# A change to a kernel

A Trainium2 kernel in raw Bass. Each change is traced through the code before it is run; then its result is given, and at the end why.

## The inputs

From the reference program:

~~~python
D_MODEL = 1024
BATCH = 1
SEQ = 256
DEPTH = 2
GRID_W = 64
CTX_LEN = 256
CHUNK = 64
GLA_HEADS = 4
GLA_DK = 64
GLA_DV = 128
GLA_GATE_RANK = 16
GLA_GATE_TAU = 16.0
ATT_Q_HEADS = 8
ATT_KV_HEADS = 2
ATT_HEAD_DIM = 64
ATT_GROUP = ATT_Q_HEADS // ATT_KV_HEADS
ROPE_AXIS_DIM = ATT_HEAD_DIM // 2
ROPE_THETA = 10000.0
Q_BLOCK = 128
HGRN_HEADS = 8
HGRN_DF = 128
HGRN_DV = D_MODEL // HGRN_HEADS
D_FF = ((8 * D_MODEL + 3 * 256 - 1) // (3 * 256)) * 256
EVEN_SIZES = (GLA_HEADS * GLA_DK, GLA_HEADS * GLA_DK, GLA_HEADS * GLA_DV, GLA_HEADS * GLA_DV, 2 * GLA_GATE_RANK,
              ATT_Q_HEADS * ATT_HEAD_DIM, ATT_KV_HEADS * ATT_HEAD_DIM, ATT_KV_HEADS * ATT_HEAD_DIM)
ODD_SIZES = (HGRN_HEADS * HGRN_DF,) * 3 + (HGRN_HEADS * HGRN_DV,) * 2
EVEN_MIX = GLA_HEADS * GLA_DV + ATT_Q_HEADS * ATT_HEAD_DIM
ODD_MIX = HGRN_HEADS * HGRN_DV
N_HEADS = 16
N_KV_HEADS = 4
HEAD_DIM = D_MODEL // N_HEADS
GROUP = N_HEADS // N_KV_HEADS
ROT_DIM = HEAD_DIM // 4
TOP_K = 2
def setup_inputs(seed=0):
    out = dict(first_inputs(seed))
    for name, value in second_inputs(seed + 1).items():
        if name != "x":
            out[name + "_2"] = value
    return out
def setup_inputs(seed=0):
    import zlib
    import numpy as np
    out = dict(_drawn_inputs(seed))
    spreads = {}
    factors = {'gla_b_gate': 4.051,
     'gla_out_norm': 10.73,
     'att_q_norm': 8.0,
     'att_k_norm': 8.0,
     'hgrn_lower_bounds': 7.287,
     'hgrn_out_norm': 14.629,
     'sinks_2': 8.0,
     'norm_post_mix': 3.277,
     'norm_pre_ffn': 2.768,
     'norm_post_ffn': 3.286}
    for name, (base, spread) in spreads.items():
        noise = np.random.default_rng([zlib.crc32(name.encode()), seed]).standard_normal(out[name].shape)
        drawn = base * np.exp(spread * noise) if base else spread * noise
        out[name] = jnp.asarray(drawn.astype(out[name].dtype))
    for name, factor in factors.items():
        out[name] = (out[name] * factor).astype(out[name].dtype)
    return out
~~~

## The kernel

This version passes the check below. Parts that the changes do not touch are left out, as marked.

~~~python
from contextlib import ExitStack
import numpy as np
import concourse.bass as bass
from concourse import mybir
F32 = mybir.dt.float32
I32 = mybir.dt.int32
U32 = mybir.dt.uint32
ALU = mybir.AluOpType
ACT = mybir.ActivationFunctionType
AX = mybir.AxisListType
P = 128
D = 1024
KD = D // P
# ... lines 14 to 17 left out
SLOTS = 3
# ... lines 19 to 23 left out
ATT_D = 64
# ... lines 25 to 27 left out
C_SEL = C_ONES + P
# ... lines 29 to 39 left out
def constants():
# ... lines 41 to 71 left out
    inv = theta ** (-np.arange(0, axis, 2, dtype=np.float32) / axis)
# ... lines 73 to 83 left out
class Signal:
    def __init__(self, handle, owner):
        self.handle, self.owner, self.base = handle, owner, START
    def at(self, n):
        return self.base + n
    def passed(self, n):
        self.base += n
class Chain:
    def __init__(self, handle):
        self.handle, self.base, self.n, self.extra, self.per = handle, 0, 0, 0, 0
    def link(self, eng, ins):
        self.n += 1
        ins.then_inc(self.handle, 1)
        eng.wait_ge(self.handle, self.base + self.n + self.extra)
# ... lines 98 to 103 left out
class Ring:
    def __init__(self, loaded, free):
        self.loaded, self.free, self.pos = loaded, free, 0
    def slot(self, j):
        return (self.pos + j) % SLOTS
    def round(self, j):
        return (self.pos + j) // SLOTS
def program(nc, a, out):
# ... lines 112 to 127 left out
    ring_free = [signal(f"ring_free{s}", "tensor") for s in range(SLOTS)]
    ring = Ring(ring_loaded, ring_free)
    loads = {q: [[sem(f"loads_{q}{k}"), 0] for k in range(5)] for q in ("act", "pool")}
    act_chain, dve_chain, pool_chain = Chain(sem("act_chain")), Chain(sem("dve_chain")), Chain(sem("pool_chain"))
    loads_ready = signal("loads_ready", "gpsimd")
# ... lines 133 to 143 left out
    sel = lambda r, n: const[0:n, C_SEL + r * P:C_SEL + (r + 1) * P]
# ... lines 145 to 149 left out
    def load(eng, queue, *pairs):
        for n in range(0, len(pairs), 5):
            under_way = list(zip(loads[queue], pairs[n:n + 5]))
            for s, (dst, src) in under_way:
                s[1] += 16
                eng.dma_start(dst, src).then_inc(s[0], 16)
            for s, _ in under_way:
                eng.wait_ge(s[0], s[1])
    waited = {e: sem(f"waited_{e}") for e in ("tensor", "scalar", "gpsimd")}
    def settle(eng):
        eng.sem_inc(waited["tensor" if eng is nc.tensor else "scalar" if eng is nc.scalar else "gpsimd"], 1)
    def meet():
        for e in met:
            met[e][1] += 1
        def body(name):
            def _(eng):
                eng.drain().then_inc(met[name][0], 1)
                for other in met:
                    if other != name:
                        eng.wait_ge(met[other][0], met[other][1])
# ... lines 170 to 176 left out
    def stream(sp, j, src, turn=0):
        rows, width = src.shape[1], src.shape[2]
        sp.wait_ge(ring_free[ring.slot(j)].handle, START + ring.round(j) + turn)
        sp.dma_start(slot_view(j, rows, width), src).then_inc(ring_loaded[ring.slot(j)], 16)
    def await_item(pe, j, turn=0):
        pe.wait_ge(ring_loaded[ring.slot(j)], 16 * (ring.round(j) + 1) + 16 * turn)
    def free_item(j):
        nc.tensor.drain().then_inc(ring_free[ring.slot(j)].handle, 1)
# ... lines 185 to 188 left out
    def start():
        with ExitStack() as cx:
# ... lines 191 to 193 left out
            def counters(owner):
                def _(eng):
                    for s in signals:
                        if s.owner == owner:
                            eng.sem_inc(s.handle, START)
# ... lines 199 to 223 left out
    def modulate(layer):
        items = 6
        with ExitStack() as cx:
# ... lines 227 to 261 left out
            def _(pool):
# ... lines 263 to 267 left out
                pool.sem_inc(loads_ready.handle, 1)
            @block.vector
            def _(dve):
                dve.wait_ge(loads_ready.handle, loads_ready.at(1))
                per = items + 4
                with dve.Fori(0, 2) as site:
                    dve_chain.enter(site, per)
                    dve.wait_ge(S["mod_cols"].handle, S["mod_cols"].at(0) + site)
                    for q in range(items):
# ... lines 277 to 284 left out
                        nc.vector.sem_inc(S["mod_taken"].handle, 1)
# ... lines 286 to 289 left out
                        if q == 3:
                            nc.vector.sem_inc(S["mod_rows"].handle, 1)
# ... lines 292 to 369 left out
    def turn(src, tiles, parts=KD):
# ... lines 371 to 391 left out
    def linear(w, tiles, take, cuts, parts=KD, turns=None):
        with ExitStack() as cx:
# ... lines 394 to 402 left out
            def _(pe):
                for n, (j, t, lo, hi, o) in enumerate(groups):
                    if n == 0 or groups[n - 1][0] != j:
                        await_item(pe, j, turns["tensor"] * CHUNKS2 if turns else 0)
# ... lines 407 to 478 left out
    class Hidden:
        def __init__(self, cx, width):
# ... lines 481 to 486 left out
            self.ps_u = pb(cx, "ps_ffn_up", [P, 2, 512])
            self.ps_t = pb(cx, "ps_ffn_turn", [P, 8, P])
# ... lines 489 to 494 stand in the diff
                for k in range(KD):
                    mm = nc.tensor.matmul(ps[:, h, 0:hw], act_tile(k, t), view[:, k, h * hw:(h + 1) * hw],
                                          start=k == 0, stop=k == KD - 1)
            mm.then_inc(ready.handle, 1)
        def pe_gate(pe, n, view, t):
            product(pe, H.ps_g, n, view, t, S["ffn_silu"], S["ffn_gate"])
        def pe_up(pe, n, view, t):
            product(pe, H.ps_u, n, view, t, S["ffn_hidden"], S["ffn_up"])
        def pe_turn(pe, n):
            pe.wait_ge(S["ffn_hidden"].handle, S["ffn_hidden"].at(1) + n)
            pe.wait_ge(S["ffn_turned_taken"].handle, S["ffn_turned_taken"].at(0) + n)
            settle(pe)
            for i, (o, m) in enumerate(H.parts):
                mm = nc.tensor.transpose(H.ps_t[0:m, i, :], H.hid[:, o:o + m], ident)
            mm.then_inc(S["ffn_turned"].handle, 1)
        def pe_down(pe, n, view):
            pe.wait_ge(S["ffn_turned_taken"].handle, S["ffn_turned_taken"].at(1) + n)
            pe.wait_ge(S["ffn_added"].handle, S["ffn_added"].at(0) + n)
            for h in range(2):
                for i, (o, m) in enumerate(H.parts):
# ... lines 515 to 522 stand in the diff
        def act_turned(act, n):
            act.wait_ge(S["ffn_turned"].handle, S["ffn_turned"].at(1) + n)
            act.wait_ge(S["ffn_down"].handle, S["ffn_down"].at(0) + n)
            full = H.width // P
            last = nc.scalar.activation(H.hidT[:, 0:full, :], H.ps_t[:, 0:full, :], ACT.Copy)
            if H.width % P:
# ... lines 529 to 543 stand in the diff
    def down_view(j, width):
        return ring_buf[:, ring.slot(j), 0:(width + P - 1) // P * D].rearrange("p (k n) -> p k n", n=D)
    def stream_down(sp, j, w, row, width, turn=0):
        full, rest = width // P, width % P
        view = down_view(j, width)
        sp.wait_ge(ring_free[ring.slot(j)].handle, START + ring.round(j) + turn)
        h = ring_loaded[ring.slot(j)]
        if rest:
            sp.dma_start(view[0:rest, full, :], w[bass.ds(row + full * P, rest), :]).then_inc(down_rest, 16)
        sp.dma_start(view[:, 0:full, :], w[bass.ds(row, full * P), :].rearrange("(k p) n -> p k n", p=P))\
# ... lines 554 to 556 left out
    def feed_forward(w_gate, w_up, w_down, width, tiles, Y):
# ... lines 558 to 561 left out
        with ExitStack() as cx:
            H = Hidden(cx, width)
            S = s_ffn
            add = lambda y, ps: nc.vector.tensor_tensor(y, y, ps, ALU.add)
            pe_gate, pe_up, pe_turn, pe_down, act_silu, act_turned, dve_hidden, dve_add = ffn_steps(
# ... lines 567 to 601 left out
            def _(pe):
# ... lines 603 to 606 left out
                def chunk(c, last):
# ... lines 608 to 630 left out
                    free_item(2)
                with pe.Fori(0, chunks - 1) as c:
                    chunk(c, False)
                chunk(chunks - 1, True)
            for s in S.values():
                s.passed(chunks * nt)
            if rest:
                down_rest_count[0] += chunks
# ... lines 639 to 645 stand in the diff
    class Recurrence:
        def __init__(self, cx, width, scale, room=None):
            self.width, self.scale = width, scale
# ... lines 649 to 652 left out
            self.decay = ring_buf[0:K, ring.slot(0), KD * 512:KD * 512 + 2 * NL * P]\
# ... lines 654 to 656 left out
            if room is None:
# ... lines 658 to 669 left out
        def tables(self):
            return ((self.sums[:, :, :, :].rearrange("p d l n -> p (d l n)"), a["table"][:, C_SUM:C_REST]),
                    (self.rest[:, :, :].rearrange("p d n -> p (d n)"), a["table"][:, C_REST:C_MASK]),
                    (self.mask[:, :, :, :].rearrange("p d l n -> p (d l n)"), a["table"][:, C_MASK:C_GRID]))
    def recurrence(R, units, first, last, operands, o_acc, start_units=None):
        S, K = s_rec, R.width
# ... lines 676 to 695 left out
        def pe_out(pe, u, i):
# ... lines 697 to 708 left out
            mm.then_inc(S["rec_out"].handle, 1)
# ... lines 710 to 716 left out
        def dve_q(dve, u, i):
# ... lines 718 to 720 left out
            dve.wait_ge(S["rec_out"].handle, S["rec_out"].at(-1) + u)
# ... lines 722 to 736 left out
        def dve_mask(dve, u, i):
            d, t = units[i]
            dve.wait_ge(S["rec_scores"].handle, S["rec_scores"].at(1) + u)
            dve.wait_ge(S["rec_out"].handle, S["rec_out"].at(0) + u)
            nc.vector.tensor_tensor(R.masked[:, :, :], R.ps_scores[:, :, :], R.mask[:, d, :, :], ALU.mult)\
                .then_inc(S["rec_masked"].handle, 1)
        def dve_state(dve, u, i):
            d, t = units[i]
            dve.wait_ge(S["rec_out"].handle, S["rec_out"].at(1) + u)
# ... lines 746 to 783 left out
    GH, GK, GV, RANK = 4, 64, 128, 16
    O_Q, O_K, O_V, O_G, O_Z = 0, 256, 512, 1024, 1536
    O_AQ, O_AK, O_AV, O_END = 1568, 2080, 2208, 2336
# ... lines 787 to 789 left out
    def gla_gates(A, g):
        with ExitStack() as cx:
# ... lines 792 to 800 left out
            def _(pool):
                load(pool, "pool", (w[:, :, :], a["gla_w_gate"][0].rearrange("d r n -> r d n")),
                     (b[:, :, :], a["gla_b_gate"][0:1]))
                pool.sem_inc(loads_ready.handle, 1)
            @block.tensor
            def _(pe):
# ... lines 807 to 812 left out
                pe.wait_ge(loads_ready.handle, loads_ready.at(1))
# ... lines 814 to 846 left out
    def gla_heads(A, g):
        with ExitStack() as cx:
            R = Recurrence(cx, GK, 1.0 / 16.0, hT[:, :, :].rearrange("p k n -> p (k n)"))
            qs = hT[:, KD - 1, 256:512].rearrange("p (t n) -> p t n", t=4)
            vs = A[:, :, O_AK:O_AV]
            o = A[:, :, O_AV:O_END]
            ks = sb(cx, "gla_k", [P, 4, GK])
            gs = sb(cx, "gla_g", [P, 4, 2, GK])
# ... lines 855 to 858 left out
            gain = sb(cx, "gla_gain", [P, GV])
            S = s_rec
            units = [(0, 0), (1, 1), (0, 1), (1, 0), (0, 2), (1, 3), (0, 3), (1, 2)]
            tensor, scalar, gpsimd, vector = recurrence(
                R, units, first=(0, 1), last=(6, 7),
                operands=lambda d, t: (gs[:, t, d, :], ks[:, t, :], vs[:, t, :], qT[:, t, :], kT[:, t, :]),
# ... lines 865 to 867 left out
            def _(pool):
                load(pool, "pool", *R.tables(), (gain[:, :], a["gla_out_norm"][0:1, :].partition_broadcast(P)))
# ... lines 870 to 882 stand in the diff
                    link_g(nc.gpsimd.tensor_scalar(rstd[:, :], rstd[:, :], 1.0 / GV, EPS_RMS, ALU.mult, ALU.add))
                    nc.gpsimd.tensor_tensor(rstd[:, :], rstd[:, :], half_power.to_broadcast([P, 4]), ALU.pow)\
# ... lines 885 to 887 left out
            def _(pe):
                pe.wait_ge(loads_ready.handle, loads_ready.at(1))
                with pe.Fori(0, GH) as h:
                    pe.wait_ge(S["rec_staged"].handle, S["rec_staged"].at(1) + h)
                    pe.wait_ge(S["rec_decays"].handle, S["rec_decays"].at(0) + h * n)
                    settle(pe)
                    for t in range(4):
                        nc.tensor.transpose(R.ps_sums[0:GK, t, :], qs[:, t, :], ident)
                    for t in range(4):
                        mm = nc.tensor.transpose(R.ps_sums[0:GK, 4 + t, :], ks[:, t, :], ident)
                    mm.then_inc(S["rec_qk_psum"].handle, 1)
                    pe.wait_ge(S["rec_qk_ready"].handle, S["rec_qk_ready"].at(1) + h)
                    tensor(pe, h * n)
# ... lines 901 to 906 stand in the diff
                        .then_inc(S["rec_qk_ready"].handle, 1)
                    scalar(act, h * n)
            @block.vector
            def _(dve):
                dve.wait_ge(loads_ready.handle, loads_ready.at(1))
                with dve.Fori(0, GH) as h:
# ... lines 913 to 917 left out
                    nc.vector.sem_inc(S["rec_squares"].handle, 1)
# ... lines 919 to 925 left out
                    nc.vector.sem_inc(S["rec_head_done"].handle, 1)
# ... lines 927 to 938 left out
    def attend(A, q_col, k_col, v_col, kv_heads, q_tiles, heads, mask=None, sinks=None, scale=1.0):
# ... lines 940 to 949 left out
        with ExitStack() as cx:
            qs = sb(cx, "att_qs", [P, nt, group * E])
            kT = sb(cx, "att_kT", [E, kv_heads, nkt * P])
            probs = sb(cx, "att_probs_buf", [P, 2, heads, wide])
            masked = sb(cx, "att_masked", [P, 2, heads, wide]) if mask is not None else None
# ... lines 955 to 1026 left out
            def _(act):
# ... lines 1028 to 1031 left out
                def softmax(u, i):
# ... lines 1033 to 1035 left out
                    src = ps_s[i % 2] if mask is None else masked[:, i % 2, :, :]
# ... lines 1037 to 1059 left out
            def _(dve):
                links = n * (1 + (mask is not None) + 4 * (sinks is not None))
                def maxima(u, kv, i):
# ... lines 1063 to 1065 left out
                    src = ps_s[i % 2][:, :, 0:nk]
                    top = stat[:, i % 4, 0, :]
                    if mask is not None:
# ... lines 1069 to 1071 left out
                        src = masked[:, i % 2, :, 0:nk]
# ... lines 1073 to 1111 left out
    def even_queries_keys(A):
        heads = (O_AV - O_AQ) // ATT_D
        with ExitStack() as cx:
            sq = sb(cx, "qk_sq", [P, 4, heads * ATT_D])
            rstd = sb(cx, "qk_rstd_buf", [P, 4, heads])
            gain = sb(cx, "qk_gain", [P, 2, ATT_D])
# ... lines 1118 to 1120 left out
            def _(pool):
# ... lines 1122 to 1124 left out
                pool.sem_inc(loads_ready.handle, 1)
# ... lines 1126 to 1131 left out
            def _(dve):
# ... lines 1133 to 1137 left out
                nc.vector.sem_inc(S["qk_squares"].handle, 1)
                dve.wait_ge(loads_ready.handle, loads_ready.at(1))
# ... lines 1140 to 1175 left out
    def silu_columns(A, lo, hi):
        @block.scalar
        def _(act):
            nc.scalar.activation(A[:, :, lo:hi], A[:, :, lo:hi], ACT.Silu).then_inc(s_silu.handle, 1)
# ... lines 1180 to 1201 left out
        ("hg_lb_psum", "tensor"), ("hg_lb_ready", "vector"), ("hg_psum", "tensor"), ("hg_taken", "scalar"),
        ("hg_forget", "vector"), ("hg_log", "scalar"), ("hg_k", "vector"))}
    def odd_mixer(O):
        w = by_rows(a["odd_w_in"][0])
        col = lambda which, h: w[:, :, bass.ds(h * P + which * D, P)]
        Q, FF, FB, I, OG = range(5)
        with ExitStack() as cx:
            R = Recurrence(cx, P, 1.0)
            lb = sb(cx, "hg_lb", [2, D])
            lb1 = sb(cx, "hg_lb1", [2, D])
            lbb = sb(cx, "hg_lbb", [P, 2, 2, P])
            qs = sb(cx, "hg_q", [P, 2, P])
            og = sb(cx, "hg_og", [P, 2, P])
            vs = sb(cx, "hg_v", [P, 4, P])
            tanh = sb(cx, "hg_tanh", [P, 4, 2, P])
            ks = sb(cx, "hg_k_buf", [P, 4, 2, P])
            gs = sb(cx, "hg_g", [P, 4, 2, P])
# ... lines 1219 to 1222 left out
            gain = sb(cx, "hg_gain", [P, P])
            ctx_k = sb(cx, "hg_ctx_k", [P, 4, P])
            sq = R.masked[:, 0:2, :]
            S, Z = s_rec, s_odd
            seq_tensor, seq_scalar, seq_gpsimd, seq_vector = recurrence(
                R, [(0, 2), (1, 3), (0, 3), (1, 2)], first=(), last=(2, 3),
                operands=lambda d, t: (gs[:, t, d, :], ks[:, t, d, :], vs[:, t, :], qT[:, t - 2, :], kT[:, d, t - 2, :]),
# ... lines 1230 to 1232 left out
            def _(sp):
                with sp.Fori(0, HH) as h:
                    for j, parts in enumerate(((FF, FB), (I, Q), (OG,))):
                        sp.wait_ge(ring_free[ring.slot(j)].handle, START + ring.round(j) + h)
                        view = slot_view(j, KD, 256)
                        for i, which in enumerate(parts):
                            landed = ring_loaded[ring.slot(j)] if i == 0 else odd_second[j]
# ... lines 1240 to 1247 stand in the diff
                    seq_gpsimd(pool, h * 4)
                    pool.wait_ge(S["rec_squares"].handle, S["rec_squares"].at(1) + h)
                    settle(pool)
                    link_g(nc.gpsimd.tensor_scalar(rstd[:, :], rstd[:, :], 1.0 / P, EPS_RMS, ALU.mult, ALU.add))
                    nc.gpsimd.tensor_tensor(rstd[:, :], rstd[:, :], half_power.to_broadcast([P, 2]), ALU.pow)\
                        .then_inc(S["rec_rms"].handle, 1)
                pool_chain.leave(HH)
            def lower_bounds_vector(dve):
                top, b0, b1, inv = (tanh[0:2, :, :, :].rearrange("p t d n -> p (t d n)"),
                                    lb[:, :], lb1[:, :], gs[0:2, :, :, :].rearrange("p t d n -> p (t d n)"))
                dve.wait_ge(loads_ready.handle, loads_ready.at(1))
                link_v(nc.vector.tensor_tensor(top, b0, b1, ALU.max))
                link_v(nc.vector.tensor_tensor(b0, b0, top, ALU.subtract))
                link_v(nc.vector.tensor_tensor(b1, b1, top, ALU.subtract))
                nc.vector.sem_inc(Z["bound_ready"].handle, 1)
                dve.wait_ge(Z["bound_exp"].handle, Z["bound_exp"].at(1))
                link_v(nc.vector.tensor_tensor(top, b0, b1, ALU.add))
                link_v(nc.vector.reciprocal(inv, top))
                link_v(nc.vector.tensor_tensor(top, b1, inv, ALU.mult))
                link_v(nc.vector.tensor_tensor(b1, b0, inv, ALU.mult))
                link_v(nc.vector.tensor_copy(b0, top))
                nc.vector.sem_inc(Z["bound_ready"].handle, 1)
# ... lines 1270 to 1273 left out
                    if t >= 2:
                        yield t, "og"
            GR = list(groups())
# ... lines 1277 to 1296 stand in the diff
                        dst = banks[n % 4].rearrange("p l n -> p (l n)")[:, 0:width]
                        for k in range(KD):
                            mm = nc.tensor.matmul(dst, hT[:, k, t * P:(t + 1) * P], view[:, k, 0:width],
                                                  start=k == 0, stop=k == KD - 1)
                        mm.then_inc(Z["hg_psum"].handle, 1)
                    for j in range(3):
                        free_item(j)
                    pe.wait_ge(Z["hg_k"].handle, Z["hg_k"].at(1) + h)
                    pe.wait_ge(Z["hg_taken"].handle, Z["hg_taken"].at(NG) + h * NG)
                    for t in range(2):
                        nc.tensor.transpose(R.ps_sums[:, t, :], qs[:, t, :], ident)
                    for d in range(2):
                        for t in range(2):
# ... lines 1310 to 1315 stand in the diff
                            early = t == d
                            mm = nc.tensor.matmul(dst, R.rest[:, d, :], gs[:, t, d, :], start=True, stop=not early)
                            if early:
                                mm = nc.tensor.matmul(dst, ones, gs[:, 1 - t, d, :], start=False, stop=True)
                    mm.then_inc(C["ctx_sums"].handle, 1)
                    pe.wait_ge(S["rec_qk_ready"].handle, S["rec_qk_ready"].at(1) + h)
                    def context_state():
                        pe.wait_ge(C["ctx_k_end"].handle, C["ctx_k_end"].at(1) + h)
                        for d in range(2):
                            for t in range(2):
                                mm = nc.tensor.matmul(R.ps_state[:, d * P:(d + 1) * P], ctx_k[:, 2 * t + d, :],
                                                      vs[:, t, :], start=t == 0, stop=t == 1)
# ... lines 1328 to 1332 left out
            def _(act):
                nc.scalar.preload_act_table_set("natural_log_exp_and_others")
                act.wait_ge(Z["bound_ready"].handle, Z["bound_ready"].at(1))
                nc.scalar.activation(lb[:, :], lb[:, :], ACT.Exp)
                nc.scalar.activation(lb1[:, :], lb1[:, :], ACT.Exp).then_inc(Z["bound_exp"].handle, 1)
                with act.Fori(0, HH) as h:
                    banks = [R.ps_scores[:, 0:4, :], R.ps_scores[:, 4:8, :], R.ps_sums[:, 0:4, :], R.ps_sums[:, 4:8, :]]
                    nc.scalar.preload_act_table_set("silu_and_others")
                    act.wait_ge(S["rec_head_done"].handle, S["rec_head_done"].at(0) + h)
                    for n, (t, kind) in enumerate(GR):
                        act.wait_ge(Z["hg_psum"].handle, Z["hg_psum"].at(n + 1) + h * NG)
                        src = banks[n % 4].rearrange("p l n -> p (l n)")
# ... lines 1345 to 1353 left out
                        last.then_inc(Z["hg_taken"].handle, 1)
                    nc.scalar.preload_act_table_set("natural_log_exp_and_others")
                    act.wait_ge(Z["hg_forget"].handle, Z["hg_forget"].at(1) + h)
                    nc.scalar.activation(gs[:, :, :, :], gs[:, :, :, :], ACT.Ln).then_inc(Z["hg_log"].handle, 1)
                    act.wait_ge(S["rec_qk_psum"].handle, S["rec_qk_psum"].at(1) + h)
                    nc.scalar.activation(qT[:, :, :], R.ps_sums[:, 0:2, :], ACT.Copy)
                    nc.scalar.activation(kT[:, :, :, :].rearrange("p d t n -> p (d t) n"), R.ps_sums[:, 4:8, :], ACT.Copy)\
                        .then_inc(S["rec_qk_ready"].handle, 1)
# ... lines 1362 to 1364 left out
                        .then_inc(C["ctx_decay"].handle, 1)
                    seq_scalar(act, h * 4)
# ... lines 1367 to 1372 stand in the diff
                    link_v(nc.vector.tensor_copy(lbb[:, :, :, :].rearrange("p x d n -> p (x d n)"), R.ps_rest[:, :]))
                    for t in range(4):
                        dve.wait_ge(Z["hg_taken"].handle, Z["hg_taken"].at(GR.index((t, "f")) + 1) + h * NG)
                        link_v(nc.vector.tensor_scalar(ks[:, t, :, :], tanh[:, t, :, :], -0.5, 0.5, ALU.mult, ALU.add))
                        link_v(nc.vector.tensor_tensor(ks[:, t, :, :], ks[:, t, :, :], lbb[:, 1, :, :], ALU.mult))
                        link_v(nc.vector.tensor_scalar(gs[:, t, :, :], tanh[:, t, :, :], 0.5, 0.5, ALU.mult, ALU.add))
                        link_v(nc.vector.tensor_tensor(gs[:, t, :, :], gs[:, t, :, :], lbb[:, 1, :, :], ALU.mult))
                        link_v(nc.vector.tensor_tensor(gs[:, t, :, :], gs[:, t, :, :], lbb[:, 0, :, :], ALU.add))
                    nc.vector.sem_inc(Z["hg_k"].handle, 1)
                    link_v(nc.vector.tensor_scalar(gs[:, :, :, :].rearrange("p t d n -> p (t d n)"),
                                                   gs[:, :, :, :].rearrange("p t d n -> p (t d n)"), 1e-18, None, ALU.max))
                    nc.vector.sem_inc(Z["hg_forget"].handle, 1)
# ... lines 1385 to 1395 left out
                    nc.vector.sem_inc(S["rec_squares"].handle, 1)
# ... lines 1397 to 1400 left out
                    link_v(nc.vector.tensor_tensor(O[:, :, bass.ds(h * P, P)], o[:, :, :],
                                                   rstd[:, :].unsqueeze(2).to_broadcast([P, 2, P]), ALU.mult))
                    nc.vector.sem_inc(S["rec_head_done"].handle, 1)
                dve_chain.leave(HH)
            for k in REC_PER_UNIT:
                S[k].passed(HH * 4)
            for k in c_sig:
                c_sig[k].passed(HH)
            for k in ("rec_head_done", "rec_qk_psum", "rec_qk_ready", "rec_rms", "rec_squares"):
                S[k].passed(HH)
            for k in ("hg_psum", "hg_taken"):
# ... lines 1412 to 1418 stand in the diff
    ROT = 8
    QKV, K2, V2 = 1536, 1024, 1280
# ... lines 1421 to 1428 left out
    def rotation_table(rot):
        with ExitStack() as cx:
# ... lines 1431 to 1436 left out
            def _(pool):
# ... lines 1438 to 1440 left out
                pool.sem_inc(loads_ready.handle, 1)
            @block.vector
            def _(dve):
                dve.wait_ge(loads_ready.handle, loads_ready.at(1))
# ... lines 1445 to 1460 left out
                nc.vector.sem_inc(S["rot_angle"].handle, 1)
# ... lines 1462 to 1486 left out
    def layer_norm(Y, gain_row, shift_row):
        with ExitStack() as cx:
            gain = sb(cx, "ln_gain", [P, D])
# ... lines 1490 to 1494 left out
            def _(pool):
                load(pool, "pool", (gain[:, :], gain_row.partition_broadcast(P)),
                     (shift[:, :], shift_row.partition_broadcast(P)))
                pool.sem_inc(loads_ready.handle, 1)
# ... lines 1499 to 1504 left out
            def _(dve):
# ... lines 1506 to 1512 left out
                nc.vector.sem_inc(S["ln_var"].handle, 1)
                dve.wait_ge(loads_ready.handle, loads_ready.at(1))
# ... lines 1515 to 1523 left out
    def per_layer_input(layer, Y, turns=None):
# ... lines 1525 to 1563 left out
    CHUNKS2 = HID2 // WIDTH2
    GATE_ITEM = [0] + [3 * c - 1 for c in range(1, CHUNKS2)]
    UP_ITEM = [1] + [3 * c for c in range(1, CHUNKS2)]
    DOWN_ITEM = [3 * c + 4 for c in range(CHUNKS2 - 1)] + [3 * CHUNKS2 - 1]
    passes_of = {}
    def experts(Y):
        S = s_moe
        turn(lambda t, k: X[:, t, k * P:(k + 1) * P], LAT_TILES)
        with ExitStack() as cx:
            router = sb(cx, "moe_router", [P, KD, EXPERTS])
            lg = sb(cx, "moe_lg", [P, 2, EXPERTS])
            top = sb(cx, "moe_top_buf", [P, 2, 8])
# ... lines 1576 to 1592 left out
            back = sb(cx, "moe_back", [P, 2, P])
            ye = sb(cx, "moe_ye", [P, 1, D])
            H = Hidden(cx, WIDTH2)
# ... lines 1596 to 1599 left out
            pe_gate, pe_up, pe_turn, pe_down, act_silu, act_turned, dve_hidden, dve_add = ffn_steps(
                H, lambda k, t: xg[:, k, :], ye, add)
            @block.gpsimd
            def _(pool):
                load(pool, "pool", (router[:, :, :], a["w_router_2"][0].rearrange("(k p) e -> p k e", p=P)))
                pool.sem_inc(loads_ready.handle, 1)
            @block.tensor
            def _(pe):
                pe.wait_ge(loads_ready.handle, loads_ready.at(1))
# ... lines 1609 to 1625 left out
            def _(dve):
# ... lines 1627 to 1633 left out
                nc.vector.sem_inc(S["moe_top"].handle, 1)
# ... lines 1635 to 1643 left out
                nc.vector.sem_inc(S["moe_chosen"].handle, 1)
# ... lines 1645 to 1679 left out
                nc.vector.sem_inc(S["moe_table"].handle, 1)
                link_v(nc.vector.memset(Y[:, 2:4, :], 0.0))
            def passes(eng, name):
                eng.wait_ge(S["moe_table"].handle, S["moe_table"].at(1))
                n = eng.value_load(total[0:1, 0:1], min_val=1, max_val=11)
                passes_of[name] = n
                return n
            @block.sync
            def _(sp):
                with sp.Fori(0, passes(sp, "sync")) as p:
                    e = sp.value_load(table[0:1, 1, bass.ds(p, 1)], min_val=0, max_val=EXPERTS - 1)
                    def across(item, w, c):
                        src = a[w][0][bass.ds(e, 1)].rearrange("o (k p) n -> p (o k) n", p=P)
                        stream(sp, item[c], src[:, :, c * WIDTH2:(c + 1) * WIDTH2], p * CHUNKS2)
                    for c in range(CHUNKS2 + 1):
                        if c < CHUNKS2:
                            across(GATE_ITEM, "w_exp_gate_2", c)
                            across(UP_ITEM, "w_exp_up_2", c)
                        if c > 0:
                            src = a["w_exp_down_2"][0][bass.ds(e, 1), (c - 1) * WIDTH2:c * WIDTH2, :]
                            stream(sp, DOWN_ITEM[c - 1], src.rearrange("o (k p) n -> p (o k) n", p=P), p * CHUNKS2)
            @block.tensor
            def _(pe):
                with pe.Fori(0, passes(pe, "tensor")) as p:
                    n0 = p * CHUNKS2
# ... lines 1705 to 1710 stand in the diff
                                             start=i == 0, stop=i == 1)
                    for i in range(2):
                        mm = nc.tensor.transpose(H.ps_g[:, 0, i * P:(i + 1) * P], pick_g[:, i, :], ident)
                    mm.then_inc(S["moe_gather"].handle, 1)
                    pe.wait_ge(S["moe_xg"].handle, S["moe_xg"].at(1) + p)
                    views = [(slot_view(GATE_ITEM[c], KD, WIDTH2), slot_view(UP_ITEM[c], KD, WIDTH2),
# ... lines 1717 to 1744 stand in the diff
            def _(act):
                nc.scalar.preload_act_table_set("silu_and_others")
                with act.Fori(0, passes(act, "scalar")) as p:
                    n0 = p * CHUNKS2
                    act.wait_ge(S["moe_gather"].handle, S["moe_gather"].at(1) + p)
                    act.wait_ge(S["moe_scatter"].handle, S["moe_scatter"].at(0) + p * 2)
# ... lines 1751 to 1765 stand in the diff
                    for i in range(2):
                        nc.vector.tensor_scalar(pick[:, i, :], iota, flat(place, i), None, ALU.is_equal)
# ... lines 1768 to 1785 stand in the diff
    def rest():
        modulate(1)
        normalise(0, ALL_TILES)
# ... lines 1789 to 1791 left out
        with ExitStack() as cx:
            Y = sb(cx, "Y2", [P, 4, D])
            linear(a["odd_w_out"][0], LAT_TILES, lambda e, t, lo, hi, ps: copy_on(e, Y[:, t, lo:hi], ps),
                   [(0, 512, 512), (512, 1024, 512)])
            add_gated(0, Y, LAT_TILES)
# ... lines 1797 to 1799 left out
        with ExitStack() as cx:
            rot = sb(cx, "rot", [P, 2, 2, ROT])
            sinks = sb(cx, "sinks", [P, 16])
            Y = sb(cx, "Y3", [P, 4, D])
# ... lines 1804 to 1822 left out
    with ExitStack() as cx:
        A = sb(cx, "even_A", [P, 4, O_END])
# ... lines 1825 to 1827 left out
        Y = A[:, :, 0:D]
# ... lines 1829 to 1831 left out
    with ExitStack() as cx:
        Y = sb(cx, "Y", [P, 4, D])
# ... lines 1834 to 1858 left out
~~~

## The check

Each version is built for the chip and then run in the instruction-level simulator with its race detector on. The run must end, and the outputs must be finite and agree with the reference within bounds. A version can fail by a data race, a semaphore race, a deadlock, NaN or inf, wrong values, a read of memory that it has not written, or a refusal by the build. The simulator fills memory that was never written with NaN and refuses most reads of bytes that still belong to an earlier tile.

## Change 1, to the kernel above

~~~diff
--- before.py
+++ after.py
@@ -489,6 +489,9 @@
             self.ps_y = pb(cx, "ps_ffn_down", [P, 2, 512])
     def ffn_steps(H, act_tile, Y, add):
         S, hw = s_ffn, H.half
+        def used(eng, item):
+            if item is not None:
+                eng.sem_inc(ring_free[ring.slot(item)].handle, 1)
         def product(pe, ps, n, view, t, taken, ready):
             pe.wait_ge(taken.handle, taken.at(0) + n)
             for h in range(2):
@@ -515,8 +518,9 @@
                     mm = nc.tensor.matmul(H.ps_y[:, h, :], H.hidT[0:m, i, :], view[0:m, i, h * 512:(h + 1) * 512],
                                           start=i == 0, stop=i == len(H.parts) - 1)
             mm.then_inc(S["ffn_down"].handle, 1)
-        def act_silu(act, n):
+        def act_silu(act, n, freed=None):
             act.wait_ge(S["ffn_gate"].handle, S["ffn_gate"].at(1) + n)
+            used(nc.scalar, freed)
             act.wait_ge(S["ffn_hidden"].handle, S["ffn_hidden"].at(0) + n)
             nc.scalar.activation(H.silu[:, :].rearrange("p (h n) -> p h n", h=2), H.ps_g[:, :, 0:hw], ACT.Silu)\
                 .then_inc(S["ffn_silu"].handle, 1)
@@ -529,15 +533,17 @@
                 m = H.width % P
                 last = nc.scalar.activation(H.hidT[0:m, full, :], H.ps_t[0:m, full, :], ACT.Copy)
             last.then_inc(S["ffn_turned_taken"].handle, 1)
-        def dve_hidden(dve, n):
+        def dve_hidden(dve, n, freed=None):
             dve.wait_ge(S["ffn_silu"].handle, S["ffn_silu"].at(1) + n)
             dve.wait_ge(S["ffn_up"].handle, S["ffn_up"].at(1) + n)
+            used(nc.vector, freed)
             dve.wait_ge(S["ffn_turned"].handle, S["ffn_turned"].at(0) + n)
             nc.vector.tensor_tensor(H.hid[:, :].rearrange("p (h n) -> p h n", h=2),
                                     H.silu[:, :].rearrange("p (h n) -> p h n", h=2), H.ps_u[:, :, 0:hw],
                                     ALU.mult).then_inc(S["ffn_hidden"].handle, 1)
-        def dve_add(dve, n, t):
+        def dve_add(dve, n, t, freed=None):
             dve.wait_ge(S["ffn_down"].handle, S["ffn_down"].at(1) + n)
+            used(nc.vector, freed)
             dve.wait_ge(S["ffn_added"].handle, S["ffn_added"].at(0) + n)
             add(Y[:, t, :], H.ps_y[:, :, :].rearrange("p h n -> p (h n)")).then_inc(S["ffn_added"].handle, 1)
         return pe_gate, pe_up, pe_turn, pe_down, act_silu, act_turned, dve_hidden, dve_add
@@ -639,7 +645,7 @@
             ring.pos += 3 * chunks
             meet()
     s_rec = {n: signal(n, o) for n, o in (
-        ("rec_staged", "gpsimd"), ("rec_head_done", "vector"), ("rec_qk_psum", "tensor"), ("rec_qk_ready", "scalar"),
+        ("rec_staged", "scalar"), ("rec_head_done", "vector"), ("rec_qk_psum", "tensor"), ("rec_qk_ready", "scalar"),
         ("rec_sums", "tensor"), ("rec_decays", "scalar"), ("rec_q", "vector"), ("rec_k", "gpsimd"),
         ("rec_scores", "tensor"), ("rec_masked", "vector"), ("rec_out", "tensor"), ("rec_state", "vector"),
         ("rec_rms", "gpsimd"), ("rec_squares", "vector"))}
@@ -870,13 +876,6 @@
                 pool.sem_inc(loads_ready.handle, 1)
                 with pool.Fori(0, GH) as h:
                     pool_chain.enter(h, 1)
-                    pool.wait_ge(S["rec_head_done"].handle, S["rec_head_done"].at(0) + h)
-                    nc.gpsimd.tensor_copy(qs, A[:, :, bass.ds(h * GK + O_Q, GK)])
-                    nc.gpsimd.tensor_copy(ks[:, :, :], A[:, :, bass.ds(h * GK + O_K, GK)])
-                    for t in range(4):
-                        nc.gpsimd.tensor_copy(gs[:, t, :, :], g[:, t, :, bass.ds(h * GK, GK)])
-                    nc.gpsimd.tensor_copy(vs, A[:, :, bass.ds(h * GV + O_V, GV)])\
-                        .then_inc(S["rec_staged"].handle, 1)
                     gpsimd(pool, h * n)
                     pool.wait_ge(S["rec_squares"].handle, S["rec_squares"].at(1) + h)
                     settle(pool)
@@ -901,6 +900,14 @@
             @block.scalar
             def _(act):
                 with act.Fori(0, GH) as h:
+                    act.wait_ge(S["rec_out"].handle, S["rec_out"].at(0) + h * n)
+                    settle(nc.scalar)
+                    nc.scalar.activation(qs, A[:, :, bass.ds(h * GK + O_Q, GK)], ACT.Copy)
+                    nc.scalar.activation(ks[:, :, :], A[:, :, bass.ds(h * GK + O_K, GK)], ACT.Copy)
+                    for t in range(4):
+                        nc.scalar.activation(gs[:, t, :, :], g[:, t, :, bass.ds(h * GK, GK)], ACT.Copy)
+                    nc.scalar.activation(vs, A[:, :, bass.ds(h * GV + O_V, GV)], ACT.Copy)\
+                        .then_inc(S["rec_staged"].handle, 1)
                     act.wait_ge(S["rec_qk_psum"].handle, S["rec_qk_psum"].at(1) + h)
                     nc.scalar.activation(qT[:, :, :], R.ps_sums[0:GK, 0:4, :], ACT.Copy, scale=GK ** -0.5)
                     nc.scalar.activation(kT[:, :, :], R.ps_sums[0:GK, 4:8, :], ACT.Copy)\
@@ -1240,8 +1247,10 @@
                             sp.dma_start(view[:, :, i * P:(i + 1) * P], col(which, h)).then_inc(landed, 16)
             @block.gpsimd
             def _(pool):
-                load(pool, "pool", *R.tables(), (gain[:, :], a["hgrn_out_norm"][0:1, :].partition_broadcast(P)),
-                     (lb[:, :], a["hgrn_lower_bounds"][:, 0, :]), (lb1[:, :], a["hgrn_lower_bounds"][:, 1, :]))
+                load(pool, "pool", (lb[:, :], a["hgrn_lower_bounds"][:, 0, :]),
+                     (lb1[:, :], a["hgrn_lower_bounds"][:, 1, :]))
+                pool.sem_inc(loads_ready.handle, 1)
+                load(pool, "pool", *R.tables(), (gain[:, :], a["hgrn_out_norm"][0:1, :].partition_broadcast(P)))
                 pool.sem_inc(loads_ready.handle, 1)
                 with pool.Fori(0, HH) as h:
                     pool_chain.enter(h, 1)
@@ -1277,20 +1286,21 @@
             NG = len(GR)
             @block.tensor
             def _(pe):
-                pe.wait_ge(Z["bound_ready"].handle, Z["bound_ready"].at(2))
                 with pe.Fori(0, HH) as h:
                     pe.wait_ge(S["rec_head_done"].handle, S["rec_head_done"].at(0) + h)
-                    for x, src in enumerate((lb, lb1)):
-                        for d in range(2):
-                            mm = nc.tensor.matmul(R.ps_rest[:, (2 * x + d) * P:(2 * x + d + 1) * P], sel(d, 2),
-                                                  src[:, bass.ds(h * P, P)], start=True, stop=True)
-                    mm.then_inc(Z["hg_lb_psum"].handle, 1)
                     for j in range(3):
                         await_item(pe, j, h)
                         if j < 2:
                             pe.wait_ge(odd_second[j], 16 + 16 * h)
                     banks = [R.ps_scores[:, 0:4, :], R.ps_scores[:, 4:8, :], R.ps_sums[:, 0:4, :], R.ps_sums[:, 4:8, :]]
                     for n, (t, kind) in enumerate(GR):
+                        if n == 4:
+                            pe.wait_ge(Z["bound_ready"].handle, Z["bound_ready"].at(2))
+                            for x, src in enumerate((lb, lb1)):
+                                for d in range(2):
+                                    mm = nc.tensor.matmul(R.ps_rest[:, (2 * x + d) * P:(2 * x + d + 1) * P],
+                                                          sel(d, 2), src[:, bass.ds(h * P, P)], start=True, stop=True)
+                            mm.then_inc(Z["hg_lb_psum"].handle, 1)
                         pe.wait_ge(Z["hg_taken"].handle, Z["hg_taken"].at(n - 3) + h * NG)
                         view = slot_view({"f": 0, "iq": 1, "og": 2}[kind], KD, 256)
                         width = {"f": 256, "iq": 256 if t >= 2 else P, "og": P}[kind]
@@ -1310,6 +1320,7 @@
                             mm = nc.tensor.transpose(R.ps_sums[:, 4 + 2 * d + t, :], ks[:, 2 + t, d, :], ident)
                     mm.then_inc(S["rec_qk_psum"].handle, 1)
                     pe.wait_ge(Z["hg_log"].handle, Z["hg_log"].at(1) + h)
+                    pe.wait_ge(loads_ready.handle, loads_ready.at(2))
                     for t in range(2):
                         for d in range(2):
                             dst = R.ps_out[1][:, (2 * t + d) * P:(2 * t + d + 1) * P]
@@ -1367,6 +1378,7 @@
             @block.vector
             def _(dve):
                 lower_bounds_vector(dve)
+                dve.wait_ge(loads_ready.handle, loads_ready.at(2))
                 with dve.Fori(0, HH) as h:
                     dve_chain.enter(h, 27)
                     dve.wait_ge(Z["hg_lb_psum"].handle, Z["hg_lb_psum"].at(1) + h)
@@ -1412,7 +1424,7 @@
                 Z[k].passed(HH * NG)
             for k in ("hg_lb_psum", "hg_forget", "hg_log", "hg_k"):
                 Z[k].passed(HH)
-            Z["bound_exp"].passed(1), Z["bound_ready"].passed(2), loads_ready.passed(1)
+            Z["bound_exp"].passed(1), Z["bound_ready"].passed(2), loads_ready.passed(2)
             ring.pos += 3 * HH
             meet()
     ALPHA = (2.0 * 2) ** 0.25
@@ -1705,6 +1717,7 @@
                     pe.wait_ge(S["moe_sel"].handle, S["moe_sel"].at(1) + p)
                     pe.wait_ge(FS["ffn_turned_taken"].handle, FS["ffn_turned_taken"].at(0) + n0)
                     pe.wait_ge(FS["ffn_silu"].handle, FS["ffn_silu"].at(0) + n0)
+                    pe.wait_ge(S["moe_added"].handle, S["moe_added"].at(0) + p * 2)
                     for k in range(KD):
                         for i in range(2):
                             nc.tensor.matmul(H.ps_t[:, k, :], X[:, 2 + i, k * P:(k + 1) * P], pick[:, i, :],
@@ -1717,28 +1730,22 @@
                               down_view(DOWN_ITEM[c], WIDTH2)) for c in range(CHUNKS2)]
                     await_item(pe, 0, n0)
                     pe_gate(pe, n0, views[0][0], 0)
-                    free_item(0)
                     await_item(pe, 1, n0)
                     pe_up(pe, n0, views[0][1], 0)
-                    free_item(1)
                     for c in range(CHUNKS2):
                         if c + 1 < CHUNKS2:
                             await_item(pe, GATE_ITEM[c + 1], n0)
                             pe_gate(pe, n0 + c + 1, views[c + 1][0], 0)
-                            free_item(GATE_ITEM[c + 1])
                         pe_turn(pe, n0 + c)
                         if c + 1 < CHUNKS2:
                             await_item(pe, UP_ITEM[c + 1], n0)
                             pe_up(pe, n0 + c + 1, views[c + 1][1], 0)
-                            free_item(UP_ITEM[c + 1])
                         await_item(pe, DOWN_ITEM[c], n0)
                         pe_down(pe, n0 + c, views[c][2])
-                        free_item(DOWN_ITEM[c])
                     pe.wait_ge(FS["ffn_added"].handle, FS["ffn_added"].at(CHUNKS2) + n0)
                     for i in range(2):
-                        pe.wait_ge(S["moe_added"].handle, S["moe_added"].at(i) + p * 2)
                         for h in range(2):
-                            mm = nc.tensor.matmul(H.ps_y[:, h, :], back[:, i, :], ye[:, 0, h * 512:(h + 1) * 512],
+                            mm = nc.tensor.matmul((H.ps_y, H.ps_u)[i][:, h, :], back[:, i, :], ye[:, 0, h * 512:(h + 1) * 512],
                                                   start=True, stop=True)
                         mm.then_inc(S["moe_scatter"].handle, 1)
             @block.scalar
@@ -1751,15 +1758,14 @@
                     nc.scalar.activation(xg[:, :, :], H.ps_t[:, :, :], ACT.Copy)
                     nc.scalar.activation(back[:, :, :].rearrange("p t n -> p (t n)"), H.ps_g[:, 0, 0:256], ACT.Copy)\
                         .then_inc(S["moe_xg"].handle, 1)
-                    act_silu(act, n0)
+                    act_silu(act, n0, GATE_ITEM[0])
                     for c in range(CHUNKS2):
                         if c + 1 < CHUNKS2:
-                            act_silu(act, n0 + c + 1)
+                            act_silu(act, n0 + c + 1, GATE_ITEM[c + 1])
                         act_turned(act, n0 + c)
             @block.vector
             def _(dve):
-                with dve.Fori(0, passes(dve, "vector")) as p:
-                    n0 = p * CHUNKS2
+                def choose(p):
                     code = dve.value_load(table[0:1, 0, bass.ds(p, 1)], min_val=0, max_val=2 * EXPERTS - 1)
                     flat = lambda x, i: x[:, i, :, :].rearrange("p e h -> p (e h)")[:, bass.ds(code, 1)]
                     dve.wait_ge(S["moe_gather"].handle, S["moe_gather"].at(0) + p)
@@ -1768,18 +1774,23 @@
                         last = nc.vector.tensor_scalar(pick_g[:, i, :], iota, flat(place, i), flat(gates, i),
                                                        ALU.is_equal, ALU.mult)
                     last.then_inc(S["moe_sel"].handle, 1)
+                n_passes = passes(dve, "vector")
+                choose(0)
+                with dve.Fori(0, n_passes) as p:
+                    n0 = p * CHUNKS2
                     dve.wait_ge(S["moe_scatter"].handle, S["moe_scatter"].at(0) + p * 2)
                     nc.vector.memset(ye[:, :, :], 0.0).then_inc(ye_clear.handle, 1)
                     dve.wait_ge(ye_clear.handle, ye_clear.at(1) + p)
-                    dve_hidden(dve, n0)
+                    dve_hidden(dve, n0, UP_ITEM[0])
                     for c in range(CHUNKS2):
                         if c + 1 < CHUNKS2:
-                            dve_hidden(dve, n0 + c + 1)
-                        dve_add(dve, n0 + c, 0)
+                            dve_hidden(dve, n0 + c + 1, UP_ITEM[c + 1])
+                        dve_add(dve, n0 + c, 0, DOWN_ITEM[c])
+                    choose(p + 1)
                     for i in range(2):
                         dve.wait_ge(S["moe_scatter"].handle, S["moe_scatter"].at(i + 1) + p * 2)
                         dve.wait_ge(S["moe_added"].handle, S["moe_added"].at(0) + p * 2)
-                        add(Y[:, 2 + i, :], H.ps_y[:, :, :].rearrange("p h n -> p (h n)"))\
+                        add(Y[:, 2 + i, :], (H.ps_y, H.ps_u)[i][:, :, :].rearrange("p h n -> p (h n)"))\
                             .then_inc(S["moe_added"].handle, 1)
             loads_ready.passed(1)
             meet()
~~~

### Trace

1. The hunks in the diff's order.
- `used` adds a `sem_inc` on `ring_free[slot]`. `act_silu`, `dve_hidden` and `dve_add` gain `freed`.
- `rec_staged` changes owner from gpsimd to scalar.
- In `gla_heads` the staging copies of `qs, ks, gs, vs` move from pool to scalar. Their wait changes from `rec_head_done` to `rec_out`.
- In `odd_mixer` the loads split in two, with `loads_ready` raised twice.
- PE's `bound_ready.at(2)` wait and the four `ps_rest` matmuls move from before the groups to `n == 4`.
- PE and vector gain `loads_ready.at(2)` waits, and `passed(2)` replaces `passed(1)`.
- In `experts`, PE gains a `moe_added` wait, the `free_item` calls go, the second scatter uses `H.ps_u`, and `choose` is pulled one pass ahead.

2. Ring frees. Does an increment from two engines on one `ring_free` semaphore confuse SP's wait? `GATE_ITEM` is 0, 2, 5, ..., `UP_ITEM` is 1, 3, 6, ..., and `DOWN_ITEM` is 4, 7, ..., ending at 3·CHUNKS2−1. With `ring.pos` at a multiple of 3, slot 0 holds gate 0 (freed by scalar), then ups 1, 2, ... (vector). Slot 1 holds up 0, then downs (vector). Slot 2 holds gates 1, 2, ... (scalar), then the last down (vector). Another `pos` only rotates the slots. Item 3 is loaded only after slot 0's first free. Its own free follows that load through `ring_loaded`, PE and `ffn_up`. So the vector increment is ordered behind SP's wait, and a second increment cannot meet an earlier threshold. Every item is freed once: CHUNKS2 increments per slot per pass, which equals `turn`'s step.

3. Does the free come after the matmuls have finished reading the slot? `used` follows `wait_ge(S["ffn_gate"]...at(1)+n)`, and that increment sits on the last matmul. The Trainium skill, "TensorE: Matmul & The Clock Gate", states that MATMULs complete in program order. The slot is therefore read out. `ffn_up` and `ffn_down` are built the same way.

4. GLA staging at h = 0: `rec_out.at(0)+0` is met at once, as `rec_head_done.at(0)+0` was. At h = 1 scalar waits for n = 8 `rec_out` increments. Can a reader of head 0's `gs`, `ks`, `vs` or `qs` remain? `qs` is read by the transposes before `rec_qk_psum`. `gs` feeds the sums, and `vs` the output and state products, all on PE. Vector's reading of `ks` feeds those products. The unit bodies are left out, but the printed waits place `rec_out` last in a unit. At h = 3 the threshold is 24, which is whole heads again.

5. Does lifting the wait for vector's head end leave a collision in `A`? Vector's output for head h must not overwrite a later head's Q, K or V, since the serial version would already read damaged columns. So it cannot meet scalar's read for head h+1. `o` is only at O_AV:O_END, and `vs` is at O_AK:O_AV. `ps_sums` is rewritten after `rec_decays.at(0)+h*n`. The new copies are SBUF to SBUF on ScalarE, which is legal. Only the `vs` copy carries the increment. The Trainium skill, "PSUM — Partial Sum Buffer", gives ScalarE's queue as strict FIFO, which covers the queue order of the earlier copies.

6. Odd loads. The first `load` brings `lb` and `lb1`, then `loads_ready` goes up by 1. The second brings three tables and `gain`, then it goes up again. `lower_bounds_vector` waits `at(1)` and touches only `lb`, `lb1`, `tanh` and `gs`. PE's first use of `R.rest` comes after `at(2)`; vector's loop, with the mask and `gain`, comes after `at(2)`. Both increments come from pool in order, and `passed(2)` matches.

7. The moved `bound_ready` wait. What did the old line guard besides `lb` and `lb1`? Before, PE issued nothing in this block until `bound_ready.at(2)`, so no `hg_psum` and no scalar evacuation could precede the end of `lower_bounds_vector`. Now groups n = 0..3 need only `rec_head_done.at(0)+0`, the ring items, and `hg_taken.at(n-3)`, which is at or below its base for n ≤ 3.

8. What does the prologue use? `top, b0, b1, inv = (tanh[0:2, :, :, :]..., lb, lb1, gs[0:2, :, :, :]...)`. `tanh` is [P, 4, 2, P], so `top` is all 4·2·128 = 1024 columns of `tanh` on partitions 0 and 1. After `bound_exp.at(1)`, vector runs `top = b0 + b1`, `inv = 1/top`, `top = b1·inv`, `b1 = b0·inv`, `b0 = top`, and only then raises `bound_ready` to 2.

9. Who else writes `tanh`, and when? Vector reads `tanh[:, t, :, :]` after `hg_taken.at(GR.index((t, "f")) + 1)`, and `hg_taken` is owned by scalar, which raises it after its evacuation. So scalar writes `tanh[:, t]` from an "f" group's bank. The exact evacuation instruction is left out, but no other printed producer exists. The first "f" groups lie at the front of `GR`, whose generator is partly left out.

10. Scalar by hand: `wait bound_ready.at(1)`, Exp on `lb`, Exp on `lb1` with `bound_exp`, then h = 0. It waits `rec_head_done.at(0)` (met) and `hg_psum.at(1)`, then writes `tanh[:, 0, :, :]` on all 128 partitions, 0 and 1 included. `hg_psum.at(1)` comes from PE's group 0, which no longer depends on vector. Vector's five linked operations start only when `bound_exp` arrives, exactly when scalar becomes free to enter the loop.

11. Could another wait close this? `rec_head_done.at(0)` is already met at h = 0. `hg_taken.at(-3)` is met. `await_item` and `odd_second` concern SP's weight loads, and SP's waits concern ring slots. The new `bound_ready.at(2)` at n = 4 stands after the first four products, too late for their `hg_psum`. Vector's `loads_ready.at(2)` holds only vector's loop. Nothing orders scalar's write of `tanh[0:2, 0]` against vector's write and read of `top`: two engines, the same SBUF bytes. The same missing edge could let scalar's value be overwritten by `top`, giving wrong gates on two rows.

12. `gs` as `inv`: its loop writes are vector's own, in order, and scalar's Ln waits `hg_forget`. That half is clear. `ps_rest` at n = 4 of a later head follows `rec_head_done.at(0)+h`.

13. Experts. `choose(p+1)` waits `moe_gather.at(0)+p+1`, so PE has read `pick` and `pick_g`. The scatters into `ps_y` and `ps_u` follow `ffn_added.at(CHUNKS2)+n0`, hence all `ffn_hidden` reads of `ps_u`. PE's next pass waits `moe_added` for p·2 before reusing either bank. The last trip reads `table` at index n_passes; the table's width is left out, so an overrun cannot be judged.

14. Weighing: the ring frees, the GLA staging and the expert scatter all have closing waits. The odd mixer's scratch alias lost its only edge and arises at head 0 on the ordinary path, earlier than the experts. Whether the two accesses overlap in time varies, but the missing order does not. The forecast is a report of unordered accesses on `tanh` between ScalarE and VectorE.

Verdict before the run: it fails with a data race (chance of passing: 7 in 100).

### Result

The version failed with a data race.

~~~text
RaceCondition: Single-core race (core 0)
WRITE(hg_tanh) without proper synchronization with prior op WRITE(hg_tanh) which is Activation instruction #312, but this WRITE is only synchronized with Activation instructions through #311.
Prior Instruction I-4555 : ACT Activation wait:S[hg_psum]>=R[Activation_tmp_4552] out=[dt.float32@hg_tanh_set:[[1024, 128], [1, 256]]] in=[dt.float32@ps_rec_scores_2_set:[[1024, 128], [1, 256]], 0, 0.5, 0] func=ActivationFunctionType.Tanh  update:S[hg_taken]++1
Current Instruction I-4656 : DVE TensorTensor wait:S[bound_exp]>=5 out=[dt.float32@hg_tanh_set:[[1024, 2], [1, 1024]]] in=[dt.float32@hg_lb_set:[[1024, 2], [1, 1024]], dt.float32@hg_lb1_set:[[1024, 2], [1, 1024]]] op=AluOpType.add  update:S[dve_chain]++1
~~~

## Trying a fix

Steps 10 and 11 found this. ACT's I-4555, Activation #312, is the `Tanh` into `hg_tanh`; DVE's I-4656, waiting `bound_exp>=5`, is the add into `top`, synchronized only through #311. ScalarE needs its own `bound_ready.at(2)` wait before the loop; PE's groups can stay early.

~~~diff
--- before.py
+++ after.py
@@ -1347,4 +1347,5 @@
                 nc.scalar.activation(lb[:, :], lb[:, :], ACT.Exp)
                 nc.scalar.activation(lb1[:, :], lb1[:, :], ACT.Exp).then_inc(Z["bound_exp"].handle, 1)
+                act.wait_ge(Z["bound_ready"].handle, Z["bound_ready"].at(2))
                 with act.Fori(0, HH) as h:
                     banks = [R.ps_scores[:, 0:4, :], R.ps_scores[:, 4:8, :], R.ps_sums[:, 0:4, :], R.ps_sums[:, 4:8, :]]
~~~

VectorE raises `bound_ready` to 2 only after its last linked use of `top`, so every `Tanh` then follows the scratch work. That work needs only `bound_exp`, raised before the new wait, so no cycle forms, and no count or space changes. The experts' edits now run after the cured race: `choose(p + 1)` reads one `table` entry past the last pass, whose width and contents are not printed. That is the main remaining risk. Chance of passing: 82 in 100.

The patched version passed the check.

The run confirms that ScalarE's own `bound_ready` wait closes the race on `tanh`; the patched version was not run on a chip. It cures the fault and gives up the overlap of head 0's first evacuations with the prologue. Moving the scratch to another buffer was an alternative. The forecast's "needs only `bound_exp`" is false: the prologue also waits `loads_ready.at(1)`. The width of `table` stays unseen.

## Why change 1 failed

Two accesses to the same SBUF bytes from different engines, at least one of them a write, need an order made by waits, direct or through another engine. Before the change, PE waited for `Z["bound_ready"].at(2)` ahead of its loop, and that protected `tanh` through `hg_psum`. ScalarE's own wait for `at(1)` never did.

On a chip the hazard is the same: the Trainium skill's "Trainium Architecture — The Big Picture" says that engines run in parallel and that unsynced access to the same memory is a real hazard.

The trace in hindsight. Steps 7 to 11 decided it.

One detail is false, in step 4: "place `rec_out` last in a unit". `dve_state` waits `rec_out.at(1) + u`, so Vector's state work follows it. The step's conclusion stands for the staged buffers, but rested on left-out unit bodies. Step 9 inferred the `tanh` writer from left-out lines, and the message confirms it.

The patched version keeps the GLA staging, the ring frees, the early PE groups and `choose(p + 1)`. The simulator raised nothing there, which leaves the chip and the unseen table width open.

To carry over. When a wait is moved later inside an engine's program, list every buffer that it protected through other engines, including scratch views that borrow a later stage's tile, not just the operands of the moved instructions.
